# A change to a kernel

A Trainium2 kernel in Tile. Each change is traced through the code before it is run; then its result is given, and at the end why.

## The inputs

From the reference program:

~~~python
D_MODEL = 1024
BATCH = 1
SEQ = 256
DEPTH = 2
HEAD_DIM = 64
ROPE_THETA = 10000.0
EPS = 1e-6
NEG = -1e30
TINY = 1e-30
FORCE_SCORE = 1e9
DIL_PAIRS = ((128, 1), (512, 4), (2048, 16))
N_DIL = 3
A_HEADS_PER_GROUP = 8
A_HEADS = N_DIL * A_HEADS_PER_GROUP
A_BLOCK = 128
A_OUT = A_HEADS_PER_GROUP * HEAD_DIM
B_Q_HEADS = 8
B_KV_HEADS = 2
B_GQA = B_Q_HEADS // B_KV_HEADS
CMP_LEN = 32
CMP_STRIDE = 16
CMP_HIDDEN = 256
SEL_LEN = 64
N_SELECT = 16
WIN = 512
B_BLOCK = 128
B_OUT = B_Q_HEADS * HEAD_DIM
D_FF = 2816
CONV_W = 3
A_QKV = 3 * A_HEADS * HEAD_DIM
B_QD = B_Q_HEADS * HEAD_DIM
B_KV = 3 * 2 * B_KV_HEADS * HEAD_DIM
B_GATE = 3 * B_Q_HEADS
MERGE = 2 * D_MODEL
N_IN = A_QKV + B_QD + B_KV + B_GATE + MERGE
IN_SPLITS = (A_QKV, A_QKV + B_QD, A_QKV + B_QD + B_KV, A_QKV + B_QD + B_KV + B_GATE)
kernel_name = 'hybrid_dilated_nsa_convffn'
_drawn_inputs = setup_inputs
def setup_inputs(seed: int = 0) -> dict:
    key = jax.random.key(seed)
    ks = jax.random.split(key, 18)
    def nrm(k, shape, fan):
        return jax.random.normal(k, shape, jnp.float32) * fan ** -0.5
    def gain(k, shape):
        return 1.0 + 0.01 * jax.random.normal(k, shape, jnp.float32)
    return {
        'x': jax.random.normal(ks[0], (BATCH, SEQ, D_MODEL), jnp.float32),
        'norm_mix_g': gain(ks[1], (DEPTH, D_MODEL)),
        'w_in': nrm(ks[2], (DEPTH, D_MODEL, N_IN), D_MODEL),
        'a_q_g': gain(ks[3], (DEPTH, HEAD_DIM)),
        'a_k_g': gain(ks[4], (DEPTH, HEAD_DIM)),
        'b_q_g': gain(ks[5], (DEPTH, HEAD_DIM)),
        'b_k_g': gain(ks[6], (DEPTH, 3, HEAD_DIM)),
        'cmp_pos': 0.02 * jax.random.normal(ks[7], (DEPTH, 2, CMP_LEN, HEAD_DIM), jnp.float32),
        'cmp_w1': nrm(ks[8], (DEPTH, 2, CMP_LEN * HEAD_DIM, CMP_HIDDEN), CMP_LEN * HEAD_DIM),
        'cmp_w2': nrm(ks[9], (DEPTH, 2, CMP_HIDDEN, HEAD_DIM), CMP_HIDDEN),
        'w_proj_a': nrm(ks[10], (DEPTH, A_OUT, D_MODEL), A_OUT),
        'w_proj_b': nrm(ks[11], (DEPTH, B_OUT, D_MODEL), B_OUT),
        'w_out': nrm(ks[12], (DEPTH, D_MODEL, D_MODEL), D_MODEL),
        'norm_ffn_g': gain(ks[13], (DEPTH, D_MODEL)),
        'w_up': nrm(ks[14], (DEPTH, D_MODEL, 2 * D_FF), D_MODEL),
        'conv_w': nrm(ks[15], (DEPTH, CONV_W, D_FF), CONV_W),
        'conv_b': 0.01 * jax.random.normal(ks[16], (DEPTH, D_FF), jnp.float32),
        'w_down': nrm(ks[17], (DEPTH, D_FF, D_MODEL), D_FF),
    }
def setup_inputs(seed=0):
    import zlib
    import numpy as np
    out = dict(_drawn_inputs(seed))
    spreads = {}
    factors = {'norm_mix_g': 8.0,
     'a_q_g': 8.0,
     'a_k_g': 8.0,
     'b_q_g': 8.0,
     'b_k_g': 8.0,
     'cmp_pos': 8.0,
     'norm_ffn_g': 5.255,
     'conv_b': 7.788}
    for name, (base, spread) in spreads.items():
        noise = np.random.default_rng([zlib.crc32(name.encode()), seed]).standard_normal(out[name].shape)
        drawn = base * np.exp(spread * noise) if base else spread * noise
        out[name] = __import__('jax').numpy.asarray(drawn.astype(out[name].dtype))
    for name, factor in factors.items():
        out[name] = (out[name] * factor).astype(out[name].dtype)
    return out
~~~

## The kernel

This version passes the check below. Parts that the changes do not touch are left out, as marked.

~~~python
from collections import deque
from contextlib import ExitStack
import numpy as np
import concourse.bass as bass
import concourse.tile as tile
from concourse import mybir
from concourse._compat import with_exitstack
from concourse.masks import make_identity
F32 = mybir.dt.float32
F32R = mybir.dt.float32r
AF = mybir.ActivationFunctionType
ALU = mybir.AluOpType
AX = mybir.AxisListType
PSUM = bass.MemoryType.PSUM
P = 128
D = 1024
S = 256
DEPTH = 2
DFF = 2816
NFT = DFF // P
EPS = 1e-6
NEG = -1e30
TINY = 1e-30
DILS = (1, 4, 16)
C_GELU = 0.7978845608028654
UW = 2048
A_SEGS = [(kind, hp, g) for hp in range(4) for kind in "qkv" for g in range(3)]
# ... lines 28 to 41 left out
N_UNITS = len(layer_units())
def _unit_width(u):
    if u[0] == "in" and u[1] == "c11":
        return 4 * 280
    if u[0] == "down" and u[2] == 5:
        return 2 * 512
    return UW
# ... lines 49 to 59 left out
        def tiles(w):
            k, n = w.shape
            return w.reshape(k // P, P, n).transpose(1, 0, 2).reshape(P, -1)
# ... lines 63 to 82 left out
def shape_tables():
    half = 32
    inv = (np.float32(10000.0) ** (-np.arange(half, dtype=np.float32) / np.float32(half))).astype(np.float32)
    def cs(pos):
        ang = pos.astype(np.float32)[:, None] * inv[None, :]
        c, s = np.cos(ang).astype(np.float32), np.sin(ang).astype(np.float32)
        return np.concatenate([c, c], 1), np.concatenate([-s, s], 1)
# ... lines 90 to 94 left out
    ropec = 8 * np.stack([np.tile(cc, (8, 1)), np.tile(sc, (8, 1))], 1)
# ... lines 96 to 112 left out
def swap_halves(ap):
    r = ap.rearrange("p h (u d) -> p h u d", u=2)
    a = [list(z) for z in r.ap]
    off = r.offset + a[2][0]
    a[2][0] = -a[2][0]
    return bass.AP(tensor=r.tensor, offset=off, ap=a)
@with_exitstack
def block_kernel(ctx, tc, x_in, ws, g_norm, g_rope, pos, w2, conv, rope_c, ropec_c, mask_c, misc_c, out):
    nc = tc.nc
    V, A, G, T = nc.vector, nc.scalar, nc.gpsimd, nc.tensor
    com = ctx.enter_context(tc.tile_pool(name="com", bufs=1))
    acc_p = ctx.enter_context(tc.tile_pool(name="acc", bufs=3, space=PSUM))
    att_p = ctx.enter_context(tc.tile_pool(name="att", bufs=5, space=PSUM))
    def acc():
        t = acc_p.tile([P, 512], F32, name="acc")
        return t
    def att():
        t = att_p.tile([P, 512], F32, name="att")
        return t
    x = com.tile([P, 2, D], F32, name="x")
    for t in range(2):
        A.dma_start(x[:, t], x_in[t * P:(t + 1) * P])
    ident = com.tile([P, P], F32, name="ident")
    make_identity(nc, ident)
    mhalf = com.tile([P, 16], F32, name="mhalf")
    G.memset(mhalf, -0.5)
    masks = com.tile([P, 4, S], F32, name="masks")
    misc = com.tile([P, 200], F32, name="misc")
    ropec = com.tile([P, 2, 64], F32, name="ropec")
# ... lines 142 to 145 left out
    units = [(l,) + u for l in range(DEPTH) for u in layer_units()]
    split = {}
    nxt = [0]
    def prepare(upto):
        while nxt[0] < len(units) and nxt[0] <= upto:
            i = nxt[0]
            u = units[i][1:]
            w = _unit_width(u)
            raw = com.tile([P, UW], F32, name="raw", bufs=3)
            nc.sync.dma_start(raw[:, :w], ws[i][:, :w])
            if u[0] == "w1":
                split[i] = (raw, None)
            else:
                hi = com.tile([P, UW], F32R, name="hi", bufs=2)
                lo = com.tile([P, UW], F32R, name="lo", bufs=2)
                A.copy(hi[:, :w], raw[:, :w])
                V.tensor_sub(lo[:, :w], raw[:, :w], hi[:, :w].bitcast(F32))
                split[i] = (hi, lo)
            nxt[0] += 1
    ui = [0]
    def next_unit(ahead=2):
        i = ui[0]
        ui[0] += 1
        prepare(i + ahead - 1)
        return split.pop(i)
    side = deque()
    active = []
    later = deque()
    def tick(depth=3):
        for fn in [later.popleft() for _ in range(len(later))]:
            fn()
        for g in list(active):
            try:
                next(g)
            except StopIteration:
                active.remove(g)
        if side and len(active) < depth:
            g = side.popleft()
            active.append(g)
            try:
                next(g)
            except StopIteration:
                active.remove(g)
    def drain():
        while side or active or later:
            tick()
    def mm3(o, a_hi, a_lo, b_hi, b_lo, first, last):
        T.matmul(o, a_hi, b_hi, start=first, stop=False)
        T.matmul(o, a_lo, b_hi, start=False, stop=False)
        T.matmul(o, a_hi, b_lo, start=False, stop=last)
    def split_evac(hi, lo, src):
        A.copy(hi, src)
        V.tensor_sub(lo, src, hi.bitcast(F32))
    def norm(t, gbc, hT):
        ss = com.tile([P, 4], F32, name="nss", bufs=2)
        for h in range(2):
            junk = com.tile([P, 512], F32, name="h", bufs=2)
# ... lines 203 to 206 left out
        for h in range(2):
            h_sb = com.tile([P, 512], F32, name="h", bufs=2)
# ... lines 209 to 215 left out
    def new_hT():
        hT = com.tile([P, 2, 8, S], F32R, name="hT")
        return hT
    def load_gain(l, i):
        gbc = com.tile([P, D], F32, name="gbc")
        G.dma_start(gbc, bass.AP(
            tensor=g_norm.tensor, offset=g_norm.offset + (l * 2 + i) * D, ap=[[0, P], [1, D]]))
        return gbc
    def attention_layer(l, pool):
        def rsqrt8(o, ss, n):
            tmp = pool.tile([P, 16], F32, name="rs_t", bufs=2)
            G.tensor_scalar(tmp[:, :n], ss, 1.0, 64 * EPS, op0=ALU.mult, op1=ALU.add)
            G.tensor_tensor(o, tmp[:, :n].rearrange("p (a b) -> p a b", b=2) if len(o.shape) == 3 else tmp[:, :n],
                            mhalf[:, :n].rearrange("p (a b) -> p a b", b=2) if len(o.shape) == 3 else mhalf[:, :n],
                            op=ALU.pow)
# ... lines 231 to 238 left out
        tabs = pool.tile([P, 2, 2, 5, 64], F32, name="tabs")
        G.dma_start(tabs.rearrange("p a t k d -> p a (t k d)"), rope_c)
        gr = pool.tile([P, 2, 6, 64], F32, name="gr", tag="pt", bufs=3)
        G.dma_start(gr, bass.AP(tensor=g_rope.tensor, offset=g_rope.offset + l * 768, ap=[[0, P], [1, 768]])
                    .rearrange("p (a k d) -> p a k d", a=2, k=6))
        post = pool.tile([P, 2, 16], F32, name="post")
        G.dma_start(post, pos[l].rearrange("p (a j) -> p a j", a=2))
        w2t = pool.tile([P, 2, 2, 64], F32, name="w2t")
# ... lines 247 to 249 left out
        for a in range(2):
            V.tensor_tensor(tabs[:, a], tabs[:, a], gr[:, a, None, 0:5, :].to_broadcast([P, 2, 5, 64]), op=ALU.mult)
        tabc = pool.tile([P, 2, 64], F32, name="tabc")
        V.tensor_tensor(tabc, ropec, gr[:, :, 5, :], op=ALU.mult)
        qscA = pool.tile([P, 2, 4, 3, 2], F32, name="qscA")
        qscB = pool.tile([P, 2, 8], F32, name="qscB")
        gs = pool.tile([P, 2, 3, 8], F32, name="gs")
        vB = pool.tile([P, 2, 2, P], F32, name="vB")
        kraw = pool.tile([P, 2, 2, P], F32, name="kraw", tag="qraw", bufs=2)
        craw = pool.tile([P, 2, 4, 64], F32, name="craw", tag="pt", bufs=3)
        ocmp = pool.tile([P, 2, 512], F32, name="ocmp")
        def big(n):
            t = pool.tile([P, 2, 4, S], F32R, name="big", bufs=4)
            return t
        qTb = big("qTb")
        kTb = big("kTb")
        oT = {}
        qkT, vA = {}, {}
        def rope_run(raw, kind, t, nh, ksc):
            t2 = pool.tile([P, 8, 64], F32, name="t2", bufs=1)
            jk = t2.rearrange("p h d -> p (h d)")
            flat = raw.rearrange("p h d -> p (h d)")
            A.activation(jk[:, :nh * 64], flat, AF.Square)
            ss = pool.tile([P, 8], F32, name="rss", bufs=2)
            V.tensor_reduce(ss[:, :nh], jk[:, :nh * 64].rearrange("p (h d) -> p h d", d=64), axis=AX.X, op=ALU.add)
            if ksc is None:
                rk = pool.tile([P, 8], F32, name="rk", bufs=2)
                rsqrt8(rk[:, :nh], ss[:, :nh], nh)
                V.tensor_tensor(raw, raw, rk[:, :nh, None].to_broadcast([P, nh, 64]), op=ALU.mult)
            else:
                rsqrt8(ksc, ss[:, :nh], nh)
            t1 = pool.tile([P, 8, 64], F32, name="t1", bufs=2)
            V.tensor_tensor(t1[:, :nh], raw, tabs[:, 0, t, kind, None, :].to_broadcast([P, nh, 64]), op=ALU.mult)
            V.tensor_tensor(t2[:, :nh].rearrange("p h (u d) -> p h u d", u=2), swap_halves(raw),
                            tabs[:, 1, t, kind].rearrange("p (u d) -> p u d", u=2)[:, None].to_broadcast([P, nh, 2, 32]),
                            op=ALU.mult)
            V.tensor_add(t1[:, :nh], t1[:, :nh], t2[:, :nh])
            return t1
        def chunk_in(c, ncols, post_fn):
            ps = [acc(), acc()]
            for kh in range(2):
                hi, lo = next_unit()
                hi = hi[:, :4 * ncols].rearrange("p (k n) -> p k n", k=4)
                lo = lo[:, :4 * ncols].rearrange("p (k n) -> p k n", k=4)
                for t in range(2):
                    for k in range(4):
                        kk = kh * 4 + k
                        tok = slice(t * P, (t + 1) * P)
                        mm3(ps[t][:, :ncols], hT[:, 0, kk, tok], hT[:, 1, kk, tok], hi[:, k], lo[:, k],
                            kh == 0 and k == 0, kh == 1 and k == 3)
                    if kh == 1:
                        post_fn(t, ps[t])
                    tick()
        def post_c10(t, ps):
            A.copy(craw[:, t], ps[:, 0:256].rearrange("p (a d) -> p a d", d=64))
            A.copy(kraw[:, t, 0], ps[:, 256:384])
            A.copy(vB[:, t, 0], ps[:, 384:512])
            rope_b(0, t)
        def post_c11(t, ps):
            A.copy(kraw[:, t, 1], ps[:, 0:128])
            A.copy(vB[:, t, 1], ps[:, 128:256])
            A.activation(gs[:, t], ps[:, 256:280].rearrange("p (a h) -> p a h", a=3), AF.Tanh, scale=0.5)
            V.tensor_scalar(gs[:, t], gs[:, t], 0.5, 0.5, op0=ALU.mult, op1=ALU.add)
            rope_b(1, t)
        def rope_b(b, t):
            r = rope_run(kraw[:, t, b].rearrange("p (h d) -> p h d", d=64), 3 + b, t, 2, None)
            rd = pool.tile([P, 2, 2, 64], F32, name="rd", bufs=1)
            V.tensor_copy(rd, r[:, 0:2, None, :].to_broadcast([P, 2, 2, 64]))
            def fin():
                ps = att()
                for kv in range(2):
                    T.transpose(ps[:, kv * P:(kv + 1) * P], rd[:, kv].rearrange("p a d -> p (a d)"), ident)
                tok = slice(t * P, (t + 1) * P)
                split_evac(kTb[:, 0, 2 * b:2 * b + 2, tok], kTb[:, 1, 2 * b:2 * b + 2, tok],
                           ps[:, :256].rearrange("p (a q) -> p a q", a=2))
            later.append(fin)
        def post_bq(t, ps):
            raw = pool.tile([P, 8, 64], F32, name="qraw", bufs=2)
            A.copy(raw, ps.rearrange("p (h d) -> p h d", d=64))
            r = rope_run(raw, 2, t, 8, qscB[:, t])
            def fin():
                p2 = att()
                for s in range(4):
                    T.transpose(p2[:, s * P:(s + 1) * P], r[:, 2 * s:2 * s + 2].rearrange("p a d -> p (a d)"), ident)
                tok = slice(t * P, (t + 1) * P)
                split_evac(qTb[:, 0, :, tok], qTb[:, 1, :, tok], p2.rearrange("p (a q) -> p a q", a=4))
            later.append(fin)
        def post_a(c):
            segs = A_SEGS[4 * c:4 * c + 4]
            runs = []
            for i, (kind, hp, g) in enumerate(segs):
                if runs and runs[-1][0] == kind and runs[-1][1] == hp:
                    runs[-1][4] += 1
                else:
                    runs.append([kind, hp, g, i, 1])
            def post(t, ps):
                tok = slice(t * P, (t + 1) * P)
                raw = None
                for kind, hp, g, i, n in runs:
                    src = ps[:, i * P:(i + n) * P]
                    if kind == "v":
                        if (hp) not in vA:
                            vA[hp] = pool.tile([P, 2, 3, P], F32, name="vA", bufs=3)
                        A.copy(vA[hp][:, t, g:g + n], src.rearrange("p (a d) -> p a d", d=P))
                        continue
                    if (kind, hp) not in qkT:
                        qkT[kind, hp] = pool.tile([P, 2, 3, S], F32R, name="qkT", bufs=5)
                    dst = qkT[kind, hp]
                    raw = pool.tile([P, 8, 64], F32, name="qraw", bufs=2)
                    A.copy(raw[:, :2 * n], src.rearrange("p (h d) -> p h d", d=64))
                    ksc = None if kind == "k" else qscA[:, t, hp, g:g + n].rearrange("p a b -> p (a b)")
                    r = rope_run(raw[:, :2 * n], 0 if kind == "q" else 1, t, 2 * n, ksc)
                    def fin(r=r, dst=dst, g=g, n=n):
                        p2 = att()
                        for s in range(n):
                            T.transpose(p2[:, s * P:(s + 1) * P],
                                        r[:, 2 * s:2 * s + 2].rearrange("p a d -> p (a d)"), ident)
                        split_evac(dst[:, 0, g:g + n, tok], dst[:, 1, g:g + n, tok],
                                   p2[:, :n * P].rearrange("p (a q) -> p a q", a=n))
                    later.append(fin)
            return post
        def scores(o, q, k):
            T.matmul(o, q[0], k[0], start=True, stop=False)
            T.matmul(o, q[1], k[0], start=False, stop=False)
            T.matmul(o, q[0], k[1], start=False, stop=True)
        def job_a(hp, t, a, sh):
            nk = P * (t + 1)
            rows = slice(64 * a, 64 * a + 64)
            tok = slice(t * P, (t + 1) * P)
            pt = pool.tile([P, 3, S], F32, name="pt", bufs=3)
            pt = pt.rearrange("p g k -> p (g k)")[:, :3 * nk]
            mx = pool.tile([P, 4], F32, name="mx", bufs=4)
            qT, kT = qkT["q", hp], qkT["k", hp]
            s = None
            for g in range(3):
                if g == 0 or (g == 2 and t == 1):
                    s = att()
                    base = g
                so = s[:, (g - base) * nk:(g - base + 1) * nk]
                scores(so, [qT[rows, i, g, tok] for i in range(2)], [kT[rows, i, g, 0:nk] for i in range(2)])
                V.tensor_tensor_reduce(out=pt[:, g * nk:(g + 1) * nk], in0=so, in1=masks[:, g, S - nk:S],
                                       scale=qscA[:, t, hp, g, a:a + 1], scalar=-3e38, op0=ALU.add, op1=ALU.max,
                                       accum_out=mx[:, g:g + 1])
            V.tensor_reduce(mx[:, 3:4], mx[:, 0:3], axis=AX.X, op=ALU.max, negate=True)
            if a == 0:
                sh["d"] = pool.tile([P, 2, 2], F32, name="da", bufs=3)
            A.activation(pt, pt, AF.Exp, bias=mx[:, 3:4], accum_out=sh["d"][:, 0, a:a + 1])
            yield
            pT = []
            nb = 3 * (t + 1)
            for b0 in range(0, nb, 3):
                p2 = att()
                for i in range(3):
                    T.transpose(p2[:, i * P:(i + 1) * P], pt[:, (b0 + i) * P:(b0 + i + 1) * P], ident)
                e = pool.tile([P, 4, P], F32, name="pT", bufs=3)
                V.tensor_copy(e[:, 0:3], p2[:, :384].rearrange("p (a q) -> p a q", a=3))
                pT += [e[:, i] for i in range(3)]
            yield
            if a == 0:
                sh["o"] = att()
            o = sh["o"][:, a * 64:(a + 1) * 64]
            for i in range(nb):
                g, kt = divmod(i, t + 1)
                T.matmul(o, pT[i], vA[hp][:, kt, g, a * 64:(a + 1) * 64], start=i == 0, stop=i == nb - 1)
            if a == 0:
                return
            V.reciprocal(sh["d"][:, 1], sh["d"][:, 0])
            osb = pool.tile([P, 2, 64], F32, name="osb", bufs=2)
            V.tensor_tensor(osb, sh["o"][:, :P].rearrange("p (a d) -> p a d", a=2),
                            sh["d"][:, 1, :, None].to_broadcast([P, 2, 64]), op=ALU.mult)
            yield
            if "a" not in oT:
                oT["a"] = big("oTa")
            p2 = att()
            T.transpose(p2[:, :P], osb.rearrange("p a d -> p (a d)"), ident)
            split_evac(oT["a"][:, 0, hp, tok], oT["a"][:, 1, hp, tok], p2[:, :P])
        def job_b(hp, t, a, sh):
            nk = P * (t + 1)
            rows = slice(64 * a, 64 * a + 64)
            tok = slice(t * P, (t + 1) * P)
            kv = hp // 2
            pt = pool.tile([P, 3, S], F32, name="pt", bufs=3)
            pt = pt.rearrange("p g k -> p (g k)")[:, :2 * nk]
            mx = pool.tile([P, 4], F32, name="mx", bufs=4)
            s = att()
            if a == 0:
                sh["d"] = pool.tile([P, 2, 2, 2], F32, name="db", bufs=3)
            scores(s[:, :2 * nk].rearrange("p (b k) -> p b k", b=2),
                   [qTb[rows, i, hp, tok] for i in range(2)], [kTb[rows, i, kv:4:2, 0:nk] for i in range(2)])
            for b in range(2):
                V.tensor_tensor_reduce(out=pt[:, b * nk:(b + 1) * nk], in0=s[:, b * nk:(b + 1) * nk],
                                       in1=masks[:, 3, S - nk:S], scale=qscB[:, t, 2 * hp + a:2 * hp + a + 1],
                                       scalar=-3e38, op0=ALU.add, op1=ALU.max, accum_out=mx[:, b:b + 1])
            V.tensor_scalar(mx[:, 2:4], mx[:, 0:2], -1.0, None, op0=ALU.mult)
            for b in range(2):
                A.activation(pt[:, b * nk:(b + 1) * nk], pt[:, b * nk:(b + 1) * nk], AF.Exp, bias=mx[:, 2 + b:3 + b],
                             accum_out=sh["d"][:, 0, b, a:a + 1])
            yield
            nb = 2 * (t + 1)
            p2 = att()
            for i in range(nb):
                T.transpose(p2[:, i * P:(i + 1) * P], pt[:, i * P:(i + 1) * P], ident)
            e = pool.tile([P, 4, P], F32, name="pT", bufs=3)
            V.tensor_copy(e[:, 0:nb], p2[:, :nb * P].rearrange("p (a q) -> p a q", a=nb))
            yield
            if a == 0:
                sh["o"] = att()
            for b in range(2):
                o = sh["o"][:, (2 * b + a) * 64:(2 * b + a + 1) * 64]
                for kt in range(t + 1):
                    T.matmul(o, e[:, b * (t + 1) + kt], vB[:, kt, b, kv * 64:(kv + 1) * 64], start=kt == 0, stop=kt == t)
            if a == 0:
                return
            d = sh["d"]
            V.reciprocal(d[:, 1], d[:, 0])
            V.tensor_tensor(d[:, 1], d[:, 1], gs[:, t, 1:3, 2 * hp:2 * hp + 2], op=ALU.mult)
            ob = pool.tile([P, 4, 64], F32, name="ob", bufs=1)
            V.tensor_tensor(ob, sh["o"][:, :256].rearrange("p (a d) -> p a d", a=4),
                            d[:, 1].rearrange("p b a -> p (b a)")[:, :, None].to_broadcast([P, 4, 64]), op=ALU.mult)
            osb = pool.tile([P, 2, 64], F32, name="osb", bufs=2)
            V.tensor_add(osb, ob[:, 0:2], ob[:, 2:4])
            V.tensor_add(osb, osb, ocmp[:, t, hp * P:(hp + 1) * P].rearrange("p (a d) -> p a d", a=2))
            yield
            if "b" not in oT:
                oT["b"] = big("oTb")
            p2 = att()
            T.transpose(p2[:, :P], osb.rearrange("p a d -> p (a d)"), ident)
            split_evac(oT["b"][:, 0, hp, tok], oT["b"][:, 1, hp, tok], p2[:, :P])
        Fc = pool.tile([P, 2, 16, 2, 16], F32, name="Fc", tag="qkT", bufs=5)
        G.memset(Fc[:, :, :, :, 15:16], 0.0)
        hps = {}
        def job_cmp1():
            for kv in range(2):
                ps = att()
                dup = pool.tile([P, 2, 2, 2, 64], F32, name="cdup", tag="pT", bufs=3)
                for h in range(2):
                    V.tensor_copy(dup[:, h], craw[:, :, 2 * kv + h, None, :].to_broadcast([P, 2, 2, 64]))
                for h in range(2):
                    for t in range(2):
                        T.transpose(ps[:, (2 * h + t) * P:(2 * h + t + 1) * P],
                                    dup[:, h, t].rearrange("p a d -> p (a d)"), ident)
                T2 = pool.tile([P, 2, S], F32, name="T2", tag="pT", bufs=3)
                pv = ps.rearrange("p (h q) -> p h q", h=2)
                A.copy(T2[0:64], pv[0:64])
                A.copy(T2[64:128, :, 0:S - 1], pv[64:128, :, 1:S])
                for h in range(2):
                    tv = T2[:, h, :].rearrange("p (c j u) -> p u j c", j=8, u=2)
                    for jh in range(2):
                        V.tensor_tensor(Fc[:, kv, 8 * jh:8 * jh + 8, h, 0:15], tv[:, 0, :, jh:15 + jh],
                                        post[:, kv, 8 * jh:8 * jh + 8, None].to_broadcast([P, 8, 15]), op=ALU.add)
                yield
        def w1_units():
            ps = att()
            hp_ = ps[:, :128].rearrange("p (v h c) -> p v h c", v=2, h=2)
            for kv in range(2):
                for uh in range(2):
                    raw, _ = next_unit()
                    raw = raw.rearrange("p (j n) -> p j n", j=8)
                    for hh in range(2):
                        for j in range(8):
                            jj = uh * 8 + j
                            T.matmul(hp_[:, kv, hh], raw[:, j, hh * P:(hh + 1) * P],
                                     Fc[:, kv, jj].rearrange("p h c -> p (h c)"),
                                     start=(kv == 0 and hh == 0 and jj == 0), stop=True,
                                     skip_group_check=True)
                        tick()
            cs = pool.tile([P, 5, P], F32, name="cs", tag="vA", bufs=3)
            hps["cs"] = cs
            hx, h2 = cs[:, 0], cs[:, 1]
            A.copy(hx, ps[:, :P])
            A.activation(h2, hx, AF.Square)
            V.tensor_scalar(h2, h2, 0.044715, 1.0, op0=ALU.mult, op1=ALU.add)
            V.tensor_tensor(h2, h2, hx, op=ALU.mult)
            A.activation(h2, h2, AF.Tanh, scale=C_GELU)
            V.scalar_tensor_tensor(hx, h2, 1.0, hx, op0=ALU.add, op1=ALU.mult)
            hr = pool.tile([P, 8, 4, 16], F32, name="hr", tag="pT", bufs=3)
            V.tensor_scalar(hr, hx.rearrange("p (a c) -> p a c", c=16)[:, :, None, :].to_broadcast([P, 8, 4, 16]),
                            0.5, None, op0=ALU.mult)
            hps["hr"] = hr.rearrange("p (v b h) g c -> p v b (h g c)", v=2, b=2)
        def job_cmp2():
            hr = hps["hr"]
            ps = att()
            for kv in range(2):
                for hh in range(2):
                    T.matmul(ps[:, kv * 64:(kv + 1) * 64], hr[:, kv, hh], w2t[:, kv, hh], start=hh == 0, stop=hh == 1)
            cs = hps["cs"]
            kc = cs[:, 2].rearrange("p (a d) -> p a d", a=2)
            A.copy(kc, ps[:, :P].rearrange("p (a d) -> p a d", a=2))
            ss = pool.tile([P, 2], F32, name="css")
            t1 = cs[:, 3].rearrange("p (a d) -> p a d", a=2)
            A.activation(t1[:, 0], kc[:, 0], AF.Square, accum_out=ss[:, 0:1])
            rsqrt8(ss[:, 1:2], ss[:, 0:1], 1)
            V.tensor_scalar(kc[:, 0], kc[:, 0], ss[:, 1:2], None, op0=ALU.mult)
            V.tensor_tensor(t1[:, 0], kc[:, 0], tabc[:, 0], op=ALU.mult)
            V.tensor_tensor(t1[:, 1].rearrange("p (u d) -> p u d", u=2), swap_halves(kc[:, 0:1])[:, 0],
                            tabc[:, 1].rearrange("p (u d) -> p u d", u=2), op=ALU.mult)
            V.tensor_add(t1[:, 0], t1[:, 0], t1[:, 1])
            V.tensor_copy(t1[:, 1], t1[:, 0])
            yield
            ps = att()
            T.transpose(ps[:, :P], t1.rearrange("p a d -> p (a d)"), ident)
            kf = cs[:, 4]
            V.tensor_tensor(kf, ps[:, :P], kbd, op=ALU.mult)
            kcT = pool.tile([P, 2, P], F32R, name="kcT")
            split_evac(kcT[:, 0], kcT[:, 1], kf)
            vcb = pool.tile([P, 8, 64], F32, name="vcb", tag="vA", bufs=3)
            V.tensor_tensor(vcb, kc[:, 1:2, :].to_broadcast([P, 8, 64]), vbd[:, :, None].to_broadcast([P, 8, 64]), op=ALU.mult)
            yield
            ps = att()
            for t in range(2):
                tok = slice(t * P, (t + 1) * P)
                for hp in range(4):
                    scores(ps[:, t * P + hp * 32:t * P + hp * 32 + 32], [qTb[:, i, hp, tok] for i in range(2)],
                           [kcT[:, i, hp * 32:(hp + 1) * 32] for i in range(2)])
            es = pool.tile([P, 16, 16], F32, name="es", tag="pt", bufs=3)
            e4 = es.rearrange("p (t h) c -> p t h c", t=2)
            for t in range(2):
                V.tensor_tensor(e4[:, t], ps[:, t * P:(t + 1) * P].rearrange("p (h c) -> p h c", h=8),
                                cmask[:, t, None, :].to_broadcast([P, 8, 16]), op=ALU.add)
            V.tensor_tensor(es, es, qscB.rearrange("p t h -> p (t h)")[:, :, None].to_broadcast([P, 16, 16]), op=ALU.mult)
            sm = pool.tile([P, 3, 16], F32, name="sm")
            V.tensor_reduce(sm[:, 0], es, axis=AX.X, op=ALU.max)
            V.tensor_tensor(es, es, sm[:, 0, :, None].to_broadcast([P, 16, 16]), op=ALU.subtract)
            A.activation(es, es, AF.Exp)
            for t in range(2):
                V.tensor_tensor(e4[:, t], e4[:, t], cvalid[:, t, None, :].to_broadcast([P, 8, 16]), op=ALU.mult)
            V.tensor_reduce(sm[:, 1], es, axis=AX.X, op=ALU.add)
            V.tensor_scalar(sm[:, 1], sm[:, 1], TINY, None, op0=ALU.max)
            V.reciprocal(sm[:, 2], sm[:, 1])
            V.tensor_tensor(sm[:, 2].rearrange("p (t h) -> p t h", t=2), sm[:, 2].rearrange("p (t h) -> p t h", t=2),
                            gs[:, :, 0, :], op=ALU.mult)
            yield
            p2 = att()
            for t in range(2):
                T.transpose(p2[:, t * P:(t + 1) * P], e4[:, t].rearrange("p h c -> p (h c)"), ident)
            eT = pool.tile([P, 2, P], F32, name="eT", tag="pT", bufs=3)
            V.tensor_copy(eT, p2[:, :256].rearrange("p (t q) -> p t q", t=2))
            yield
            for t in range(2):
                p3 = att()
                T.matmul(p3, eT[:, t], vcb.rearrange("p h d -> p (h d)"), start=True, stop=True)
                V.tensor_tensor(ocmp[:, t].rearrange("p (h d) -> p h d", h=8), p3.rearrange("p (h d) -> p h d", h=8),
                                sm[:, 2, t * 8:(t + 1) * 8, None].to_broadcast([P, 8, 64]), op=ALU.mult)
        chunk_in("c10", 512, post_c10)
        side.append(job_cmp1())
        chunk_in("c11", 280, post_c11)
        chunk_in("bq", 512, post_bq)
        drain()
        w1_units()
        side.append(job_cmp2())
        for hp in range(4):
            for t in range(2):
                sh = {}
                side.extend([job_b(hp, t, 0, sh), job_b(hp, t, 1, sh)])
        done = 0
        for c in range(9):
            chunk_in(c, 512, post_a(c))
            while done < 4 and (c + 1) * 4 >= 9 * (done + 1):
                for t in range(2):
                    sh = {}
# ... lines 610 to 612 left out
        for ab in "ba":
            th[ab] = big("th" + ab).rearrange("p a b q -> p (a b) q").bitcast(F32)
            for m in range(4):
                hi, lo = next_unit()
                hi = hi.rearrange("p (k n) -> p k n", k=8)
                lo = lo.rearrange("p (k n) -> p k n", k=8)
                ps = acc()
                for mt in range(2):
                    ms = slice(mt * P, (mt + 1) * P)
                    for k in range(8):
                        o = ps[:, mt * S:(mt + 1) * S]
# ... lines 624 to 672 left out
    def ffn_up(l, pool, hT, act):
        cw = pool.tile([P, NFT, 4], F32, name="cw")
        G.dma_start(cw, conv[l].rearrange("p (f i) -> p f i", i=4))
        for c in range(11):
            ps = []
            for gu in range(2):
# ... lines 679 to 688 left out
                if gu == 0:
                    z = pool.tile([P, 2, S], F32, name="z", bufs=3)
                    g = pool.tile([P, 2, S], F32, name="g", bufs=2)
# ... lines 692 to 721 left out
    for l in range(DEPTH):
        with tc.tile_pool(name=f"attn{l}", bufs=1, reuse_waits="tile") as pool:
# ... lines 724 to 726 left out
        def post(t):
            if not hT:
                hT.append(new_hT())
            norm(t, gbc, hT[0])
        out_proj(mT, post)
        with tc.tile_pool(name=f"ffn{l}", bufs=1, reuse_waits="tile") as pool:
            act = pool.tile([P, 2, NFT, S], F32R, name="act")
            ffn_up(l, pool, hT[0], act)
            def post2(t, n):
                if l == DEPTH - 1:
                    A.dma_start(out[t * P:(t + 1) * P, n * 512:(n + 1) * 512], x[:, t, n * 512:(n + 1) * 512])
            ffn_down(l, act, post2)
def kernel(**inp):
# ... lines 740 to 756 left out
    for name, a in host:
        a = np.ascontiguousarray(a)
        arrays[f"in_{name}_dram"] = a
        args.append(nc.dram_tensor(f"in_{name}_dram", a.shape, mybir.dt.from_np(a.dtype), kind="ExternalInput").ap())
    args.append(nc.dram_tensor("out_0_dram", (S, D), F32, kind="ExternalOutput").ap())
# ... lines 762 to 766 left out
~~~

## The check

Each version is built for the chip and then run in the instruction-level simulator with its race detector on. The run must end, and the outputs must be finite and agree with the reference within bounds. A version can fail by a data race, a semaphore race, a deadlock, NaN or inf, wrong values, a read of memory that it has not written, or a refusal by the build. The simulator fills memory that was never written with NaN and refuses most reads of bytes that still belong to an earlier tile. Tile gives a tile its slot at its first write; tiles of one tag take their slots in the order in which the code first writes them, while other ready work may be reordered; a deadlock over slots is found when the kernel is built. The race detector takes semaphore waits and drains, with what follows from them, as order. Queue order serves between TensorE's matmuls and transposes, except in the row-tile case below; on another engine it does not order a compute instruction's write after an earlier compute instruction's read, whatever the distance. It also counts as data races, when nothing orders them, two engines on one PSUM bank and 32-partition quadrant, reads included; two matmuls from different row tiles of one tiling mode into one bank and quadrant; and two Pool instructions in which different Q7 cores both read or both write the same 16 partitions, the cores being counted from each operand's start partition. A wait on an engine's compute instruction covers its earlier compute instructions. Most reads of SBUF or PSUM bytes last written under another tensor's name are refused, padding included.

## Change 1, to the kernel above

~~~diff
--- before.py
+++ after.py
@@ -153,14 +153,11 @@
             w = _unit_width(u)
             raw = com.tile([P, UW], F32, name="raw", bufs=3)
             nc.sync.dma_start(raw[:, :w], ws[i][:, :w])
-            if u[0] == "w1":
-                split[i] = (raw, None)
-            else:
-                hi = com.tile([P, UW], F32R, name="hi", bufs=2)
-                lo = com.tile([P, UW], F32R, name="lo", bufs=2)
-                A.copy(hi[:, :w], raw[:, :w])
-                V.tensor_sub(lo[:, :w], raw[:, :w], hi[:, :w].bitcast(F32))
-                split[i] = (hi, lo)
+            hi = com.tile([P, UW], F32R, name="hi", bufs=2)
+            lo = com.tile([P, UW], F32R, name="lo", bufs=2)
+            A.copy(hi[:, :w], raw[:, :w])
+            V.tensor_sub(lo[:, :w], raw[:, :w], hi[:, :w].bitcast(F32))
+            split[i] = (hi, lo)
             nxt[0] += 1
     ui = [0]
     def next_unit(ahead=2):
@@ -261,8 +258,8 @@
         def big(n):
             t = pool.tile([P, 2, 4, S], F32R, name="big", bufs=4)
             return t
-        qTb = big("qTb")
-        kTb = big("kTb")
+        qTb = pool.tile([P, 4, S], F32, name="qTb")
+        kTb = pool.tile([P, 4, S], F32, name="kTb")
         oT = {}
         qkT, vA = {}, {}
         def rope_run(raw, kind, t, nh, ksc):
@@ -320,8 +317,7 @@
                 for kv in range(2):
                     T.transpose(ps[:, kv * P:(kv + 1) * P], rd[:, kv].rearrange("p a d -> p (a d)"), ident)
                 tok = slice(t * P, (t + 1) * P)
-                split_evac(kTb[:, 0, 2 * b:2 * b + 2, tok], kTb[:, 1, 2 * b:2 * b + 2, tok],
-                           ps[:, :256].rearrange("p (a q) -> p a q", a=2))
+                A.copy(kTb[:, 2 * b:2 * b + 2, tok], ps[:, :256].rearrange("p (a q) -> p a q", a=2))
             later.append(fin)
         def post_bq(t, ps):
             raw = pool.tile([P, 8, 64], F32, name="qraw", bufs=2)
@@ -332,7 +328,7 @@
                 for s in range(4):
                     T.transpose(p2[:, s * P:(s + 1) * P], r[:, 2 * s:2 * s + 2].rearrange("p a d -> p (a d)"), ident)
                 tok = slice(t * P, (t + 1) * P)
-                split_evac(qTb[:, 0, :, tok], qTb[:, 1, :, tok], p2.rearrange("p (a q) -> p a q", a=4))
+                A.copy(qTb[:, :, tok], p2.rearrange("p (a q) -> p a q", a=4))
             later.append(fin)
         def post_a(c):
             segs = A_SEGS[4 * c:4 * c + 4]
@@ -353,7 +349,7 @@
                         A.copy(vA[hp][:, t, g:g + n], src.rearrange("p (a d) -> p a d", d=P))
                         continue
                     if (kind, hp) not in qkT:
-                        qkT[kind, hp] = pool.tile([P, 2, 3, S], F32R, name="qkT", bufs=5)
+                        qkT[kind, hp] = pool.tile([P, 3, S], F32, name="qkT", bufs=6)
                     dst = qkT[kind, hp]
                     raw = pool.tile([P, 8, 64], F32, name="qraw", bufs=2)
                     A.copy(raw[:, :2 * n], src.rearrange("p (h d) -> p h d", d=64))
@@ -364,14 +360,9 @@
                         for s in range(n):
                             T.transpose(p2[:, s * P:(s + 1) * P],
                                         r[:, 2 * s:2 * s + 2].rearrange("p a d -> p (a d)"), ident)
-                        split_evac(dst[:, 0, g:g + n, tok], dst[:, 1, g:g + n, tok],
-                                   p2[:, :n * P].rearrange("p (a q) -> p a q", a=n))
+                        A.copy(dst[:, g:g + n, tok], p2[:, :n * P].rearrange("p (a q) -> p a q", a=n))
                     later.append(fin)
             return post
-        def scores(o, q, k):
-            T.matmul(o, q[0], k[0], start=True, stop=False)
-            T.matmul(o, q[1], k[0], start=False, stop=False)
-            T.matmul(o, q[0], k[1], start=False, stop=True)
         def job_a(hp, t, a, sh):
             nk = P * (t + 1)
             rows = slice(64 * a, 64 * a + 64)
@@ -386,7 +377,7 @@
                     s = att()
                     base = g
                 so = s[:, (g - base) * nk:(g - base + 1) * nk]
-                scores(so, [qT[rows, i, g, tok] for i in range(2)], [kT[rows, i, g, 0:nk] for i in range(2)])
+                T.matmul(so, qT[rows, g, tok], kT[rows, g, 0:nk], start=True, stop=True)
                 V.tensor_tensor_reduce(out=pt[:, g * nk:(g + 1) * nk], in0=so, in1=masks[:, g, S - nk:S],
                                        scale=qscA[:, t, hp, g, a:a + 1], scalar=-3e38, op0=ALU.add, op1=ALU.max,
                                        accum_out=mx[:, g:g + 1])
@@ -402,7 +393,7 @@
                 for i in range(3):
                     T.transpose(p2[:, i * P:(i + 1) * P], pt[:, (b0 + i) * P:(b0 + i + 1) * P], ident)
                 e = pool.tile([P, 4, P], F32, name="pT", bufs=3)
-                V.tensor_copy(e[:, 0:3], p2[:, :384].rearrange("p (a q) -> p a q", a=3))
+                A.copy(e[:, 0:3], p2[:, :384].rearrange("p (a q) -> p a q", a=3))
                 pT += [e[:, i] for i in range(3)]
             yield
             if a == 0:
@@ -434,8 +425,8 @@
             s = att()
             if a == 0:
                 sh["d"] = pool.tile([P, 2, 2, 2], F32, name="db", bufs=3)
-            scores(s[:, :2 * nk].rearrange("p (b k) -> p b k", b=2),
-                   [qTb[rows, i, hp, tok] for i in range(2)], [kTb[rows, i, kv:4:2, 0:nk] for i in range(2)])
+            T.matmul(s[:, :2 * nk].rearrange("p (b k) -> p b k", b=2), qTb[rows, hp, tok], kTb[rows, kv:4:2, 0:nk],
+                     start=True, stop=True)
             for b in range(2):
                 V.tensor_tensor_reduce(out=pt[:, b * nk:(b + 1) * nk], in0=s[:, b * nk:(b + 1) * nk],
                                        in1=masks[:, 3, S - nk:S], scale=qscB[:, t, 2 * hp + a:2 * hp + a + 1],
@@ -450,7 +441,7 @@
             for i in range(nb):
                 T.transpose(p2[:, i * P:(i + 1) * P], pt[:, i * P:(i + 1) * P], ident)
             e = pool.tile([P, 4, P], F32, name="pT", bufs=3)
-            V.tensor_copy(e[:, 0:nb], p2[:, :nb * P].rearrange("p (a q) -> p a q", a=nb))
+            A.copy(e[:, 0:nb], p2[:, :nb * P].rearrange("p (a q) -> p a q", a=nb))
             yield
             if a == 0:
                 sh["o"] = att()
@@ -475,8 +466,7 @@
             p2 = att()
             T.transpose(p2[:, :P], osb.rearrange("p a d -> p (a d)"), ident)
             split_evac(oT["b"][:, 0, hp, tok], oT["b"][:, 1, hp, tok], p2[:, :P])
-        Fc = pool.tile([P, 2, 16, 2, 16], F32, name="Fc", tag="qkT", bufs=5)
-        G.memset(Fc[:, :, :, :, 15:16], 0.0)
+        Fc = {}
         hps = {}
         def job_cmp1():
             for kv in range(2):
@@ -492,47 +482,53 @@
                 pv = ps.rearrange("p (h q) -> p h q", h=2)
                 A.copy(T2[0:64], pv[0:64])
                 A.copy(T2[64:128, :, 0:S - 1], pv[64:128, :, 1:S])
+                Fv = pool.tile([P, 16, 2, 16], F32, name="Fv", tag="pt", bufs=3)
+                G.memset(Fv[:, :, :, 15:16], 0.0)
                 for h in range(2):
                     tv = T2[:, h, :].rearrange("p (c j u) -> p u j c", j=8, u=2)
                     for jh in range(2):
-                        V.tensor_tensor(Fc[:, kv, 8 * jh:8 * jh + 8, h, 0:15], tv[:, 0, :, jh:15 + jh],
+                        V.tensor_tensor(Fv[:, 8 * jh:8 * jh + 8, h, 0:15], tv[:, 0, :, jh:15 + jh],
                                         post[:, kv, 8 * jh:8 * jh + 8, None].to_broadcast([P, 8, 15]), op=ALU.add)
+                for uh in range(2):
+                    fr = big("Fr")
+                    fr = fr.rearrange("p a b q -> p a (b q)").rearrange("p a (j c) -> p a j c", j=8)
+                    for h in range(2):
+                        src = Fv[:, 8 * uh:8 * uh + 8, h, None, :].to_broadcast([P, 8, 4, 16])
+                        cs = slice(64 * h, 64 * h + 64)
+                        hi, lo = [fr[:, i, :, cs].rearrange("p j (g c) -> p j g c", g=4) for i in range(2)]
+                        split_evac(hi, lo, src)
+                    Fc[kv, uh] = fr
                 yield
         def w1_units():
             ps = att()
-            hp_ = ps[:, :128].rearrange("p (v h c) -> p v h c", v=2, h=2)
             for kv in range(2):
                 for uh in range(2):
-                    raw, _ = next_unit()
-                    raw = raw.rearrange("p (j n) -> p j n", j=8)
-                    for hh in range(2):
-                        for j in range(8):
-                            jj = uh * 8 + j
-                            T.matmul(hp_[:, kv, hh], raw[:, j, hh * P:(hh + 1) * P],
-                                     Fc[:, kv, jj].rearrange("p h c -> p (h c)"),
-                                     start=(kv == 0 and hh == 0 and jj == 0), stop=True,
-                                     skip_group_check=True)
-                        tick()
+                    hi, lo = [z.rearrange("p (j n) -> p j n", j=8) for z in next_unit()]
+                    fr = Fc[kv, uh]
+                    o = ps[:, kv * 256:(kv + 1) * 256]
+                    for j in range(8):
+                        jj = uh * 8 + j
+                        mm3(o, fr[:, 0, j], fr[:, 1, j], hi[:, j], lo[:, j], jj == 0, jj == 15)
+                    tick()
+            hid = pool.tile([P, 512], F32, name="hid", tag="t1", bufs=2)
+            A.activation(hid, ps, AF.Square)
+            V.tensor_scalar(hid, hid, 0.044715, 1.0, op0=ALU.mult, op1=ALU.add)
+            V.tensor_tensor(hid, hid, ps, op=ALU.mult)
+            A.activation(hid, hid, AF.Tanh, scale=C_GELU)
+            V.scalar_tensor_tensor(hid, hid, 1.0, ps, op0=ALU.add, op1=ALU.mult)
+            hps["hid"] = hid
+        def job_cmp2():
+            ps = att()
+            for i in range(4):
+                T.transpose(ps[:, i * P:(i + 1) * P], hps["hid"][:, i * P:(i + 1) * P], ident)
+            hr = pool.tile([P, 2, 2, P], F32, name="hr", tag="pT", bufs=3)
+            A.activation(hr.rearrange("p v b r -> p (v b r)"), ps, AF.Copy, scale=0.5)
+            yield
             cs = pool.tile([P, 5, P], F32, name="cs", tag="vA", bufs=3)
-            hps["cs"] = cs
-            hx, h2 = cs[:, 0], cs[:, 1]
-            A.copy(hx, ps[:, :P])
-            A.activation(h2, hx, AF.Square)
-            V.tensor_scalar(h2, h2, 0.044715, 1.0, op0=ALU.mult, op1=ALU.add)
-            V.tensor_tensor(h2, h2, hx, op=ALU.mult)
-            A.activation(h2, h2, AF.Tanh, scale=C_GELU)
-            V.scalar_tensor_tensor(hx, h2, 1.0, hx, op0=ALU.add, op1=ALU.mult)
-            hr = pool.tile([P, 8, 4, 16], F32, name="hr", tag="pT", bufs=3)
-            V.tensor_scalar(hr, hx.rearrange("p (a c) -> p a c", c=16)[:, :, None, :].to_broadcast([P, 8, 4, 16]),
-                            0.5, None, op0=ALU.mult)
-            hps["hr"] = hr.rearrange("p (v b h) g c -> p v b (h g c)", v=2, b=2)
-        def job_cmp2():
-            hr = hps["hr"]
             ps = att()
             for kv in range(2):
                 for hh in range(2):
                     T.matmul(ps[:, kv * 64:(kv + 1) * 64], hr[:, kv, hh], w2t[:, kv, hh], start=hh == 0, stop=hh == 1)
-            cs = hps["cs"]
             kc = cs[:, 2].rearrange("p (a d) -> p a d", a=2)
             A.copy(kc, ps[:, :P].rearrange("p (a d) -> p a d", a=2))
             ss = pool.tile([P, 2], F32, name="css")
@@ -550,8 +546,6 @@
             T.transpose(ps[:, :P], t1.rearrange("p a d -> p (a d)"), ident)
             kf = cs[:, 4]
             V.tensor_tensor(kf, ps[:, :P], kbd, op=ALU.mult)
-            kcT = pool.tile([P, 2, P], F32R, name="kcT")
-            split_evac(kcT[:, 0], kcT[:, 1], kf)
             vcb = pool.tile([P, 8, 64], F32, name="vcb", tag="vA", bufs=3)
             V.tensor_tensor(vcb, kc[:, 1:2, :].to_broadcast([P, 8, 64]), vbd[:, :, None].to_broadcast([P, 8, 64]), op=ALU.mult)
             yield
@@ -559,8 +553,8 @@
             for t in range(2):
                 tok = slice(t * P, (t + 1) * P)
                 for hp in range(4):
-                    scores(ps[:, t * P + hp * 32:t * P + hp * 32 + 32], [qTb[:, i, hp, tok] for i in range(2)],
-                           [kcT[:, i, hp * 32:(hp + 1) * 32] for i in range(2)])
+                    T.matmul(ps[:, t * P + hp * 32:t * P + hp * 32 + 32], qTb[:, hp, tok], kf[:, hp * 32:(hp + 1) * 32],
+                             start=True, stop=True)
             es = pool.tile([P, 16, 16], F32, name="es", tag="pt", bufs=3)
             e4 = es.rearrange("p (t h) c -> p t h c", t=2)
             for t in range(2):
~~~

### Trace

**Step 1. Hunks in order.**
- `prepare`: w1 units are now also split into `hi`, `lo` (F32R, two slots each).
- `qTb`, `kTb`: leave tag `big`, become own F32 tiles `[P, 4, S]`.
- `rope_b.fin`, `post_bq.fin`, `post_a.fin`: one `A.copy` each instead of `split_evac`.
- `qkT`: F32 `[P, 3, S]`, six slots instead of five.
- `scores` removed; `job_a`, `job_b`, `job_cmp2` use single fp32 matmuls.
- pT copies in `job_a`, `job_b` go from V to A.
- `Fc`: now a dict; `Fv` in tag `pt`, four `Fr` in tag `big`.
- `w1_units`: operands swapped, `mm3` into `ps` columns 0:256 and 256:512, GELU into `hid` (tag `t1`).
- `job_cmp2`: four transposes, `hr` by activation, a new `yield`, then `cs` (tag `vA`); `kcT` removed.

**Step 2. Weight stream.** `next_unit` pops `(hi, lo)`; with `ahead=2` two units are held, and each tag has two slots. The unit's consumer comes in code before the next `next_unit`. The w1 width is 2048, equal to `UW`. The packed layout (pack_stream) is left out, but old and new code both read it as `p (j n)` with j=8, n=256 and contract over partitions. This closes on the same indexing.

**Step 3. qTb, kTb.** `kTb[:, 2 * b:2 * b + 2, tok]` is written for b=0,1 and t=0,1: all four rows and both halves. `qTb[:, :, tok]` is written for t=0,1. Do all writes precede `job_cmp2`? `drain()` runs `later` before `w1_units`. Closed. The job_b right operand `kTb[rows, kv:4:2, 0:nk]` has 2*nk columns, at most 512, one bank. F32 meets F32 in every new matmul.

**Step 4. Fr.** `big` is `[P, 2, 4, 256]`, viewed as `[P, 2, 8, 128]`. For h=0 columns 0:64, for h=1 columns 64:128, seen as g=4, c=16. The source `Fv[:, 8*uh:8*uh+8, h, None, :]` broadcasts to `[P, 8, 4, 16]`, same shape. `V.tensor_sub` takes three free dims in src, as `swap_halves(raw)` in `rope_run` already needs. All 128 columns are written. Column 15 of `Fv` comes from the memset, columns 0:15 from the two jh trips, so each element has a writer.
Does T2 column 255 of the upper half leak? With u=0 the highest token read is 15*16+14=254; not read.

**Step 5. Slots.** `Fr` takes the four `big` slots; they die in `w1_units`, before `oTb`, `oTa`. Tag `pt` is first written by gr, craw, Fv0, Fv1; Fv1 takes gr's slot, and gr's last reader, the `tabc` product, is far earlier. `Fv` holds 2048 bytes against pt's 3072. SBUF: qTb and kTb add 8192, qkT goes from 30720 to 18432, kcT frees 2048; the total shrinks.

**Step 6. w1_units PSUM.** mm3 for kv=0 starts at jj=0 and ends at jj=15 before kv=1 starts at columns 256:512. The Trainium skill's PSUM page says a first-flag matmul clears bits, not data, over the bank. kv=0's sum is finished and its data stays. The later V ops on `ps` each have one PSUM input; `hid` is SBUF. `hid` has 512 columns, equal to the `t1` tile. Its last read is in `job_cmp2`'s first part, before any c=0 `rope_run`. The four transposes give hid blocks (kv, hh) by row, matching `hr[:, kv, hh]`, and hid is `(1+tanh)*x` with 0.5 applied on the copy. Values agree.

**Step 7. The new yield.** Does anything count on the number of parts in `job_cmp2`? `ocmp` is written only in its last part, and read in job_b, a=1:
`V.tensor_add(osb, osb, ocmp[:, t, hp * P:(hp + 1) * P]...)`.
Only the turn order of `tick` puts the write before the read.
Parts now: C0 hr; C1 cs to t1; C2 kf, vcb; C3 es, sm; C4 eT; C5 ocmp. That is five yields, where formerly there were four and ocmp was written in C4.
Parts of job_b: B0 scores, exp; B1 transposes, `e`; B2 products, and for a=1 the ocmp read; B3 oT.

**Step 8. Ticks after `side.append(job_cmp2())`.** active is empty after `drain()`, and the ticks inside `w1_units` find nothing. The queue is cmp2, b(0,0,a0), b(0,0,a1), b(0,1,a0)... One generator is launched per tick, depth 3.
- tick 1: launch cmp2, C0.
- tick 2: C1; launch a0, B0.
- tick 3: C2; a0 B1; launch a1, B0.
- tick 4: C3; a0 B2 and `return`; a1 B1; launch b(0,1,a0) B0.
- tick 5: C4 (eT only); a1 B2, which reads `ocmp[:, 0, 0:128]`.
- tick 6: C5, the first write to `ocmp`.

In the code before the change, C4 at tick 5 was the write, and cmp2 is first in `active`, so it ran just ahead of a1's B2. The margin was zero and the new yield spends one.

**Step 9. Can another writer or the scheduler save it?** `ocmp` is a tile of its own name with bufs=1, and its only write is `V.tensor_tensor(ocmp[:, t]...` in C5. Tile takes dependencies from code order, so the read at tick 5 has no producer and the later write becomes a write after that read. In each layer it is a fresh tile from that layer's pool. The tile has no slot before its first write, and its bytes hold NaN or another tile's data.

**Step 10. Remaining places.** cs and vcb both sit in tag `vA`; kf in cs is now read in C3, before the first vA tiles need a third and fourth slot to be released out of turn. The A copies of pT out of PSUM are legal ScalarE reads. Row tiles of a=0 and a=1 scores go to separate `att()` tiles.

**Step 11. Weighing.** The read of `ocmp` before any write is fixed by the code order and happens on every schedule, in layer 0 already. NaN would be only a consequence, as the read itself is refused first. Whether the builder or the simulator reports it, the forecast is a read of memory never written.

Verdict before the run: it reads memory that it has not written, or goes out of bounds (chance of passing: 4 in 100).

### Result

The version read memory that it had not written, or went out of bounds.

~~~text
RuntimeError: Attempt to read data for sbuf tensor ocmp_162 (id: 38) accessed memory that's uninitialized
~~~

## Trying a fix

Steps 7 to 9 found this fault: the message's `ocmp_162` is the tile `ocmp`, read by `job_b` before `job_cmp2` wrote it. The added `yield` set it off. Removing that line alone restores the old turn count and keeps the new arithmetic and layouts.

~~~diff
--- before.py
+++ after.py
@@ -524,5 +524,4 @@
             hr = pool.tile([P, 2, 2, P], F32, name="hr", tag="pT", bufs=3)
             A.activation(hr.rearrange("p v b r -> p (v b r)"), ps, AF.Copy, scale=0.5)
-            yield
             cs = pool.tile([P, 5, P], F32, name="cs", tag="vA", bufs=3)
             ps = att()
~~~

With four yields left, the part that writes `ocmp` runs in tick 5, and `job_cmp2` stands first in `active`, so both halves are written before the a=1 job reads. The first part now takes two `att` tiles of five, in order, and adds no space; `cs` still comes before `vcb` and `vA`. The remaining risk is a race or value fault that the early stop hid; none shows in the printed lines. Chance of passing: 86 in 100.

The patched version passed the check.

The run confirms that the patched version passes; it was not run on a chip. The patch cures the fault: the write of `ocmp` is again issued before the read, so the read has a producer. It gives up only the added pause between `hr` and `cs`. The margin is still zero: both fall in tick 5, and only the place of `job_cmp2` in `active` puts the write first.

## Why change 1 failed

The rule comes from the code: `tick` steps each active generator once, oldest first, then launches at most one up to depth 3, and Tile derives its dependencies from the order in which the code issues instructions. In the kernel before the change only this turn order protected the read of `ocmp`.

A chip would be harmed (not run): the add takes stale bytes into `osb`, and nothing puts the write first.

The trace in hindsight. The forecast was right. Step 7 found the read whose producer depends only on turn order, and step 8 decided it; its tick table recounts correctly.

Step 3 is false at "F32 meets F32 in every new matmul": the new `mm3` in `w1_units` multiplies F32R `fr` by F32R `hi` and `lo`. Step 5 is false at "kcT frees 2048": `[P, 2, P]` at 4 bytes is 1024 per partition. The total still shrinks, by 12288 + 1024 - 8192 = 5120 bytes.

Step 2 leaned on the left-out packing; the patched version keeps that indexing and passes. The result bears out step 11's forecast: the message is a read of uninitialized memory. It does not name the layer, the instruction or the tool that reports it.

To carry over. When a change alters the turns of generators run by a round-robin `tick`, as an added or removed `yield` does, recount on which tick, and in which place within it, each tile shared between jobs is first written and first read. Turn order alone may be what puts the write first in code order.
